# RWKV chunk-inverse doubling levels: rebuilding the transposed inverse from the updated inverse, and reordering the TensorE work inside each level

A Trainium2 kernel in raw Bass, reviewed for correctness before it was run.

## The reference

~~~python
import math
import jax
import jax.numpy as jnp
from jax import lax
import numpy as np
D_MODEL = 1024
BATCH = 1
SEQ = 1024
DEPTH = 1
DEC_BATCH = 8
DEC_SEQ = 4
PAST_LEN = 8192
PAGE_SIZE = 128
S5_WIDTH = D_MODEL // 4
S5_GROUP = 16
S5_GROUPS = S5_WIDTH // S5_GROUP
S5_STATE = 64
S5_DT_MIN = 1e-3
S5_DT_MAX = 1e-1
RW_WIDTH = D_MODEL // 2
RW_HEAD = 64
RW_HEADS = RW_WIDTH // RW_HEAD
RW_DECAY_LORA = 32
RW_AAA_LORA = 32
RW_GATE_LORA = 64
RW_COLS = 3 * RW_WIDTH + RW_DECAY_LORA + RW_AAA_LORA + RW_GATE_LORA
RW_SPLITS = (RW_WIDTH, 2 * RW_WIDTH, 3 * RW_WIDTH, 3 * RW_WIDTH + RW_DECAY_LORA,
             3 * RW_WIDTH + RW_DECAY_LORA + RW_AAA_LORA)
RW_GN_EPS = 1e-5 * RW_HEAD
HG_WIDTH = D_MODEL // 4
HG_HEAD = 64
HG_HEADS = HG_WIDTH // HG_HEAD
HG_CHUNK = 16
HG_GATE_FLOOR = 1e-30
N_BRANCH = 3
IN_COLS = S5_WIDTH + RW_COLS + 4 * HG_WIDTH + N_BRANCH * D_MODEL
IN_SPLITS = (S5_WIDTH, S5_WIDTH + RW_COLS, S5_WIDTH + RW_COLS + HG_WIDTH,
             S5_WIDTH + RW_COLS + 2 * HG_WIDTH, S5_WIDTH + RW_COLS + 3 * HG_WIDTH,
             S5_WIDTH + RW_COLS + 4 * HG_WIDTH)
D_FF = 256 * ((8 * D_MODEL // 3 + 255) // 256)
CONV_W = 3
RMS_EPS = 1e-6
F32 = jnp.float32
kernel_name = 'hybrid_s5_rwkv7_hgrn2_convffn_step'
def rms_norm(x, g):
    xf = x.astype(F32)
    return xf * lax.rsqrt(jnp.mean(xf * xf, axis=-1, keepdims=True) + RMS_EPS) * g.astype(F32)
def modulate(x, g, shift, scale):
    return rms_norm(x, g) * (1.0 + scale[:, None, :]) + shift[:, None, :]
def _complex_affine_combine(e1, e2):
    a1r, a1i, b1r, b1i = e1
    a2r, a2i, b2r, b2i = e2
    return (a2r * a1r - a2i * a1i, a2r * a1i + a2i * a1r,
            a2r * b1r - a2i * b1i + b2r, a2r * b1i + a2i * b1r + b2i)
def s5_mixer(u, s_prev, lam_re, lam_im, log_dt, b_re, b_im, c_re, c_im, d_skip, w_glu, b_glu):
    n, l, _ = u.shape
    ug = u.astype(F32).reshape(n, l, S5_GROUPS, S5_GROUP)
    lr = lam_re.astype(F32)
    li = lam_im.astype(F32)
    dt = jnp.exp(log_dt.astype(F32))[:, None]
    mag = jnp.exp(lr * dt)
    ar = mag * jnp.cos(li * dt)
    ai = mag * jnp.sin(li * dt)
    den = lr * lr + li * li
    zr = ((ar - 1.0) * lr + ai * li) / den
    zi = (ai * lr - (ar - 1.0) * li) / den
    bbr = zr[..., None] * b_re - zi[..., None] * b_im
    bbi = zr[..., None] * b_im + zi[..., None] * b_re
    er = jnp.einsum('nlgc,gpc->nlgp', ug, bbr)
    ei = jnp.einsum('nlgc,gpc->nlgp', ug, bbi)
    pr = s_prev[..., 0].astype(F32)
    pi = s_prev[..., 1].astype(F32)
    er = er.at[:, 0].add(ar * pr - ai * pi)
    ei = ei.at[:, 0].add(ar * pi + ai * pr)
    ar_t = jnp.broadcast_to(ar, er.shape)
    ai_t = jnp.broadcast_to(ai, ei.shape)
    _, _, sr, si = lax.associative_scan(_complex_affine_combine, (ar_t, ai_t, er, ei), axis=1)
    y = jnp.einsum('nlgp,gcp->nlgc', sr, c_re) - jnp.einsum('nlgp,gcp->nlgc', si, c_im)
    y = y.reshape(n, l, S5_WIDTH) + d_skip * u
    y = jax.nn.gelu(y)
    y = y * jax.nn.sigmoid(y @ w_glu + b_glu)
    return y, jnp.stack([sr[:, -1], si[:, -1]], axis=-1)
def rwkv7_mixer(p, shift_prev, s_prev, mu, w0, w2, a0, a2, g2, k_k, k_a, r_k, ln_w, ln_b):
    n, l, _ = p.shape
    p = p.astype(F32)
    p_prev = jnp.concatenate([shift_prev[:, None, :].astype(F32), p[:, :-1]], axis=1)
    xm = p + (p_prev - p) * mu
    r, k, v, wd, ad, gd = jnp.split(xm, RW_SPLITS, axis=-1)
    w = -jax.nn.softplus(-(w0 + jnp.tanh(wd) @ w2)) - 0.5
    decay = jnp.exp(-jnp.exp(w))
    a = jax.nn.sigmoid(a0 + ad @ a2)
    g = jax.nn.sigmoid(gd) @ g2
    def hd(t):
        return t.reshape(n, l, RW_HEADS, RW_HEAD)
    kk = hd(k * k_k)
    kk = kk / jnp.maximum(jnp.sqrt(jnp.sum(kk * kk, axis=-1, keepdims=True)), 1e-12)
    k = hd(k * (1.0 + (a - 1.0) * k_a))
    r, v, decay, a = hd(r), hd(v), hd(decay), hd(a)
    seq = tuple(jnp.moveaxis(t, 1, 0) for t in (r, decay, k, v, -kk, kk * a))
    def step(s, inp):
        r_t, w_t, k_t, v_t, a_t, b_t = inp
        sa = jnp.einsum('nhvk,nhk->nhv', s, a_t)
        s = (s * w_t[:, :, None, :] + sa[..., None] * b_t[:, :, None, :]
             + v_t[..., None] * k_t[:, :, None, :])
        return s, jnp.einsum('nhvk,nhk->nhv', s, r_t)
    s_last, y = lax.scan(step, s_prev.astype(F32), seq)
    y = jnp.moveaxis(y, 0, 1)
    mean = jnp.mean(y, axis=-1, keepdims=True)
    var = jnp.mean(jnp.square(y - mean), axis=-1, keepdims=True)
    y = ((y - mean) * lax.rsqrt(var + RW_GN_EPS)).reshape(n, l, RW_WIDTH) * ln_w + ln_b
    bonus = jnp.sum(r * k * r_k, axis=-1, keepdims=True) * v
    y = (y + bonus.reshape(n, l, RW_WIDTH)) * g
    return y, p[:, -1], s_last
def hgrn2_mixer(q, f, i, og, s_prev, lower, norm_g):
    n, l, _ = q.shape
    lower = lower.astype(F32)
    sig_f = jax.nn.sigmoid(f.astype(F32))
    fgate = lower + (1.0 - lower) * sig_f
    log_f = jnp.log(jnp.maximum(fgate, HG_GATE_FLOOR))
    k = 1.0 - fgate
    q = jax.nn.silu(q.astype(F32))
    pad = (-l) % HG_CHUNK
    nc = (l + pad) // HG_CHUNK
    def to_blocks(t):
        t = t.reshape(n, l, HG_HEADS, HG_HEAD)
        t = jnp.pad(t, ((0, 0), (0, pad), (0, 0), (0, 0)))
        return t.reshape(n, nc, HG_CHUNK, HG_HEADS, HG_HEAD).transpose(1, 0, 3, 2, 4)
    causal = jnp.tril(jnp.ones((HG_CHUNK, HG_CHUNK), dtype=bool))[:, :, None]
    def step(s, blk):
        qc, kc, vc, gc = blk
        b = jnp.cumsum(gc, axis=2)
        o_inter = jnp.einsum('nhtk,nhkv->nhtv', qc * jnp.exp(b), s)
        diff = b[:, :, :, None, :] - b[:, :, None, :, :]
        dec = jnp.where(causal, jnp.exp(jnp.where(causal, diff, 0.0)), 0.0)
        att = jnp.einsum('nhtk,nhsk,nhtsk->nhts', qc, kc, dec)
        o_intra = jnp.einsum('nhts,nhsv->nhtv', att, vc)
        b_end = b[:, :, -1]
        s = (jnp.exp(b_end)[..., None] * s
             + jnp.einsum('nhsk,nhsv->nhkv', kc * jnp.exp(b_end[:, :, None, :] - b), vc))
        return s, o_inter + o_intra
    blocks = tuple(to_blocks(t) for t in (q, k, i.astype(F32), log_f))
    s_last, o = lax.scan(step, s_prev.astype(F32), blocks)
    o = o.transpose(1, 0, 3, 2, 4).reshape(n, nc * HG_CHUNK, HG_HEADS, HG_HEAD)[:, :l]
    o = o * lax.rsqrt(jnp.mean(o * o, axis=-1, keepdims=True) + RMS_EPS)
    o = o.reshape(n, l, HG_WIDTH) * norm_g * jax.nn.sigmoid(og)
    return o, s_last
def causal_dwconv(buf, w, b, l):
    out = b + w[0] * buf[:, 0:l]
    for j in range(1, CONV_W):
        out = out + w[j] * buf[:, j:j + l]
    return out
def run_trunk(x, c, st_s5, st_shift, st_rw, st_hg, st_conv, lower, final_g, prm):
    n, l, _ = x.shape
    cs = jax.nn.silu(c.astype(F32))
    h_res = x.astype(F32)
    out_s5, out_shift, out_rw, out_hg, out_conv = [], [], [], [], []
    for layer in range(DEPTH):
        p = {name: arr[layer] for name, arr in prm.items()}
        mod = cs @ p['w_ada'] + p['b_ada']
        sh1, sc1, gt1, sh2, sc2, gt2 = jnp.split(mod, 6, axis=-1)
        h = modulate(h_res, p['g_mix'], sh1, sc1)
        z = h @ p['w_in']
        u_a, p_b, q_c, f_c, i_c, og_c, gate_logits = jnp.split(z, IN_SPLITS, axis=-1)
        y_a, s5_new = s5_mixer(u_a, st_s5[layer], p['s5_lambda_re'], p['s5_lambda_im'],
                               p['s5_log_dt'], p['s5_b_re'], p['s5_b_im'], p['s5_c_re'],
                               p['s5_c_im'], p['s5_d'], p['s5_w_glu'], p['s5_b_glu'])
        y_b, shift_new, rw_new = rwkv7_mixer(p_b, st_shift[layer], st_rw[layer], p['rw_mu'],
                                             p['rw_w0'], p['rw_w2'], p['rw_a0'], p['rw_a2'],
                                             p['rw_g2'], p['rw_k_k'], p['rw_k_a'], p['rw_r_k'],
                                             p['rw_ln_w'], p['rw_ln_b'])
        y_c, hg_new = hgrn2_mixer(q_c, f_c, i_c, og_c, st_hg[layer], lower[layer], p['hg_norm'])
        gates = jax.nn.sigmoid(gate_logits).reshape(n, l, N_BRANCH, D_MODEL)
        merged = (gates[:, :, 0] * (y_a @ p['w_lift_a'])
                  + gates[:, :, 1] * (y_b @ p['w_lift_b'])
                  + gates[:, :, 2] * (y_c @ p['w_lift_c']))
        h_res = h_res + gt1[:, None, :] * (merged @ p['w_out'])
        h2 = modulate(h_res, p['g_ffn'], sh2, sc2)
        up = h2 @ p['w_up']
        buf = jnp.concatenate([st_conv[layer].astype(F32), up], axis=1)
        conv = causal_dwconv(buf, p['conv_w'], p['conv_b'], l)
        a_ff, b_ff = jnp.split(conv, 2, axis=-1)
        h_res = h_res + gt2[:, None, :] * ((jax.nn.gelu(a_ff) * b_ff) @ p['w_down'])
        out_s5.append(s5_new)
        out_shift.append(shift_new)
        out_rw.append(rw_new)
        out_hg.append(hg_new)
        out_conv.append(buf[:, -(CONV_W - 1):])
    y = rms_norm(h_res, final_g).astype(x.dtype)
    return y, (jnp.stack(out_s5), jnp.stack(out_shift), jnp.stack(out_rw),
               jnp.stack(out_hg), jnp.stack(out_conv))
def setup_inputs(seed: int = 0) -> dict:
    keys = iter(jax.random.split(jax.random.key(seed), 64))
    def nrm(shape, std):
        return std * jax.random.normal(next(keys), shape, F32)
    def unif(shape, lo, hi):
        return jax.random.uniform(next(keys), shape, F32, lo, hi)
    L = DEPTH
    d_in = D_MODEL ** -0.5
    n_idx = jnp.arange(S5_STATE, dtype=F32)
    return {
        'x_prompt': nrm((BATCH, SEQ, D_MODEL), 1.0),
        'x_sample': nrm((DEC_BATCH, DEC_SEQ, D_MODEL), 1.0),
        'c_prompt': nrm((BATCH, D_MODEL), 1.0),
        'c_sample': nrm((DEC_BATCH, D_MODEL), 1.0),
        'state_s5': nrm((L, DEC_BATCH, S5_GROUPS, S5_STATE, 2), 0.2),
        'state_rwkv_shift': nrm((L, DEC_BATCH, RW_COLS), 1.0),
        'state_rwkv': nrm((L, DEC_BATCH, RW_HEADS, RW_HEAD, RW_HEAD), 0.3),
        'state_hgrn': nrm((L, DEC_BATCH, HG_HEADS, HG_HEAD, HG_HEAD), 0.5),
        'state_ffn_conv': nrm((L, DEC_BATCH, CONV_W - 1, 2 * D_FF), 1.0),
        'w_ada': nrm((L, D_MODEL, 6 * D_MODEL), 0.5 * d_in),
        'b_ada': nrm((L, 6 * D_MODEL), 0.01),
        'g_mix': 1.0 + nrm((L, D_MODEL), 0.1),
        'g_ffn': 1.0 + nrm((L, D_MODEL), 0.1),
        'w_in': nrm((L, D_MODEL, IN_COLS), d_in),
        's5_lambda_re': -0.5 + nrm((L, S5_GROUPS, S5_STATE), 0.01),
        's5_lambda_im': math.pi * n_idx + nrm((L, S5_GROUPS, S5_STATE), 0.01),
        's5_log_dt': unif((L, S5_GROUPS), math.log(S5_DT_MIN), math.log(S5_DT_MAX)),
        's5_b_re': nrm((L, S5_GROUPS, S5_STATE, S5_GROUP), (2 * S5_GROUP) ** -0.5),
        's5_b_im': nrm((L, S5_GROUPS, S5_STATE, S5_GROUP), (2 * S5_GROUP) ** -0.5),
        's5_c_re': nrm((L, S5_GROUPS, S5_GROUP, S5_STATE), 0.5),
        's5_c_im': nrm((L, S5_GROUPS, S5_GROUP, S5_STATE), 0.5),
        's5_d': nrm((L, S5_WIDTH), 0.5),
        's5_w_glu': nrm((L, S5_WIDTH, S5_WIDTH), S5_WIDTH ** -0.5),
        's5_b_glu': nrm((L, S5_WIDTH), 0.01),
        'rw_mu': unif((L, RW_COLS), 0.0, 1.0),
        'rw_w0': unif((L, RW_WIDTH), -6.0, 1.0),
        'rw_w2': nrm((L, RW_DECAY_LORA, RW_WIDTH), 0.1),
        'rw_a0': nrm((L, RW_WIDTH), 0.5),
        'rw_a2': nrm((L, RW_AAA_LORA, RW_WIDTH), 0.1),
        'rw_g2': nrm((L, RW_GATE_LORA, RW_WIDTH), RW_GATE_LORA ** -0.5),
        'rw_k_k': 0.85 + nrm((L, RW_WIDTH), 0.1),
        'rw_k_a': 1.0 + nrm((L, RW_WIDTH), 0.1),
        'rw_r_k': nrm((L, RW_HEADS, RW_HEAD), 0.1),
        'rw_ln_w': 1.0 + nrm((L, RW_WIDTH), 0.1),
        'rw_ln_b': nrm((L, RW_WIDTH), 0.01),
        'hg_lb': nrm((L, HG_WIDTH), 1.0),
        'hg_norm': 1.0 + nrm((L, HG_WIDTH), 0.1),
        'w_lift_a': nrm((L, S5_WIDTH, D_MODEL), S5_WIDTH ** -0.5),
        'w_lift_b': nrm((L, RW_WIDTH, D_MODEL), RW_WIDTH ** -0.5),
        'w_lift_c': nrm((L, HG_WIDTH, D_MODEL), HG_WIDTH ** -0.5),
        'w_out': nrm((L, D_MODEL, D_MODEL), d_in),
        'w_up': nrm((L, D_MODEL, 2 * D_FF), d_in),
        'conv_w': nrm((L, CONV_W, 2 * D_FF), CONV_W ** -0.5),
        'conv_b': nrm((L, 2 * D_FF), 0.01),
        'w_down': nrm((L, D_FF, D_MODEL), D_FF ** -0.5),
        'final_g': 1.0 + nrm((D_MODEL,), 0.1),
    }
def reference(x_prompt, x_sample, c_prompt, c_sample, state_s5, state_rwkv_shift, state_rwkv,
              state_hgrn, state_ffn_conv, w_ada, b_ada, g_mix, g_ffn, w_in, s5_lambda_re,
              s5_lambda_im, s5_log_dt, s5_b_re, s5_b_im, s5_c_re, s5_c_im, s5_d, s5_w_glu,
              s5_b_glu, rw_mu, rw_w0, rw_w2, rw_a0, rw_a2, rw_g2, rw_k_k, rw_k_a, rw_r_k,
              rw_ln_w, rw_ln_b, hg_lb, hg_norm, w_lift_a, w_lift_b, w_lift_c, w_out, w_up,
              conv_w, conv_b, w_down, final_g):
    prm = {
        'w_ada': w_ada, 'b_ada': b_ada, 'g_mix': g_mix, 'g_ffn': g_ffn, 'w_in': w_in,
        's5_lambda_re': s5_lambda_re, 's5_lambda_im': s5_lambda_im, 's5_log_dt': s5_log_dt,
        's5_b_re': s5_b_re, 's5_b_im': s5_b_im, 's5_c_re': s5_c_re, 's5_c_im': s5_c_im,
        's5_d': s5_d, 's5_w_glu': s5_w_glu, 's5_b_glu': s5_b_glu,
        'rw_mu': rw_mu, 'rw_w0': rw_w0, 'rw_w2': rw_w2, 'rw_a0': rw_a0, 'rw_a2': rw_a2,
        'rw_g2': rw_g2, 'rw_k_k': rw_k_k, 'rw_k_a': rw_k_a, 'rw_r_k': rw_r_k,
        'rw_ln_w': rw_ln_w, 'rw_ln_b': rw_ln_b, 'hg_norm': hg_norm,
        'w_lift_a': w_lift_a, 'w_lift_b': w_lift_b, 'w_lift_c': w_lift_c, 'w_out': w_out,
        'w_up': w_up, 'conv_w': conv_w, 'conv_b': conv_b, 'w_down': w_down,
    }
    lbp = jax.nn.softmax(hg_lb.astype(F32), axis=0)
    lower = jnp.cumsum(lbp, axis=0) - lbp[0]
    nb = x_prompt.shape[0]
    z_s5 = jnp.zeros((DEPTH, nb) + state_s5.shape[2:], F32)
    z_shift = jnp.zeros((DEPTH, nb) + state_rwkv_shift.shape[2:], F32)
    z_rw = jnp.zeros((DEPTH, nb) + state_rwkv.shape[2:], F32)
    z_hg = jnp.zeros((DEPTH, nb) + state_hgrn.shape[2:], F32)
    z_conv = jnp.zeros((DEPTH, nb) + state_ffn_conv.shape[2:], F32)
    y_prompt, (s5_p, shift_p, rw_p, hg_p, conv_p) = run_trunk(
        x_prompt, c_prompt, z_s5, z_shift, z_rw, z_hg, z_conv, lower, final_g, prm)
    y_sample, (s5_s, shift_s, rw_s, hg_s, conv_s) = run_trunk(
        x_sample, c_sample, state_s5, state_rwkv_shift, state_rwkv, state_hgrn, state_ffn_conv,
        lower, final_g, prm)
    return (y_prompt, y_sample, s5_p, shift_p, rw_p, hg_p, conv_p, s5_s, shift_s, rw_s, hg_s, conv_s)
_drawn_inputs = setup_inputs
def setup_inputs(seed=0):
    import zlib
    import numpy as np
    out = dict(_drawn_inputs(seed))
    spreads = {}
    factors = {'s5_lambda_re': 11.768,
     's5_b_glu': 64.0,
     'rw_ln_w': 6.179,
     'rw_ln_b': 64.0,
     'hg_norm': 5.686,
     'conv_b': 22.431,
     's5_w_glu': 3.284}
    for name, (base, spread) in spreads.items():
        noise = np.random.default_rng([zlib.crc32(name.encode()), seed]).standard_normal(out[name].shape)
        drawn = base * np.exp(spread * noise) if base else spread * noise
        out[name] = jnp.asarray(drawn.astype(out[name].dtype))
    for name, factor in factors.items():
        out[name] = (out[name] * factor).astype(out[name].dtype)
    return out
~~~

## The kernel before

This version passed the check below.

Parts that the change does not touch are left out, as marked.

~~~python
import math
from contextlib import ExitStack
import concourse.bass as bass
from concourse import mybir
F32 = mybir.dt.float32
BF16 = mybir.dt.bfloat16
ALU = mybir.AluOpType
ACT = mybir.ActivationFunctionType
MUL, ADD, SUB, MAX = ALU.mult, ALU.add, ALU.subtract, ALU.max
P = 128
D = 1024
KT = D // P
TP = 1024
NS, LS = 8, 4
TS = NS * LS
T = TP + TS
DS = 4
MP = TP // DS
M = T // DS
G, GW = 3, T // 3
NSEQ = 1 + NS
SW = 256
NJ = 8
RC = 1664
RT = RC // P
HW = 256
FF = 2816
FT = FF // P
RCH = 64
NC = TP // RCH
DC = slice(TP, T)
RN = TP // RCH + 1
LEVELS = 6
C_DECAY = math.exp(-0.5)
TWO_PI_HI = 6.28125
TWO_PI_LO = 2 * math.pi - 6.28125
ROUND = 12582912.0
PI_SAFE = 3.1415925
RMS_EPS = 1e-6
GN_EPS = 1e-5 * 64
RING_OUT = 10 * G + 8 + 4 * G + G
HT = T // 2
HG = HT // 2
PRODUCTS = 7
N_SMALL = 24
HK0 = 4
HALVES = ((0, 12), (12, 22))
ROWS = (
# ... lines 49 to 72 left out
def trunk(nc, I, O):
    ctx = ExitStack()
    def sb(name, shape, dt=F32):
        return ctx.enter_context(nc.sbuf_tensor(name, shape, dt))
    with ctx:
        XQ = 9
        hT = sb("hT", [P, KT, T])
        Y = sb("Y", [P, KT, T])
        W = sb("W", [P, 2, 4096])
        PAR = sb("PAR", [P, 3, P])
        MOD = sb("MOD", [P, 48, NSEQ])
        GSC = sb("GSC", [P, 2, KT, NSEQ])
# ... lines 85 to 90 left out
        m_l0 = sb("m_l0", [P, RCH])
        idS = sb("idS", [P, RCH])
        m4 = sb("m4", [P, NS])
        resets = sb("resets", [P, T], BF16)
# ... lines 95 to 103 left out
        AR = 24220
# ... lines 105 to 113 left out
        ps = ctx.enter_context(nc.psum_tensor("ps", [P, 8, 512], F32))
        pb = [ps[:, i, :] for i in range(8)]
        sems = {}
        def sem(name):
            if name not in sems:
                sems[name] = ctx.enter_context(nc.semaphore(name))
# ... lines 120 to 141 left out
        FIR = carve(0, NJ, DS, 32)
        wglu = carve(1024, 2, SW)
        ZH = carve(2112, 4, 2, T)
        fine, coarse = ZH[:, 2, 0, 0:1024], ZH[:, 2, 1, 0:64]
        U4 = carve(11328, NJ, M)
        SS = carve(13440, 2, NJ, M + 1)
        BB = carve(13440, 2, NJ, DS, 32)
        C0 = carve(15488, 2, NJ, 32)
        BRI = carve(16000, 2, NJ, 16)
        CRI = carve(16256, 2, 2, 2, 64)
        BBt = carve(16768, 2, NJ, 16)
        CB = carve(17024, 2, NJ, 16)
        CT = carve(17280, 2, NJ, 16)
# ... lines 155 to 159 left out
        GY = carve(21840, 2, NJ, DS, 32)
# ... lines 161 to 164 left out
        KS = carve(10560, T)
# ... lines 166 to 169 left out
        HK = carve(14816, T)
# ... lines 171 to 175 left out
        Z = [carve(1065 * i, 1065) for i in range(4)]
# ... lines 177 to 181 left out
        LA, KA = carve(11940, 16, 2, RCH), carve(13988, 16, 2, RCH)
        X, XT = carve(16164, 16, RCH), carve(17188, 16, RCH)
# ... lines 184 to 192 left out
        PC = carve(22628, 16 + NS)
# ... lines 194 to 198 left out
        WS, AS, CW, KK = (carve(17188 + T * i, T) for i in range(4))
# ... lines 200 to 202 left out
        SR = C1[:, 0:512].rearrange("p (a b) -> p a b", a=8)
        SO = C1[:, 0:576].rearrange("p (a b) -> p a b", a=9)
        MG = carve(10496, KT, T)
# ... lines 206 to 209 left out
        UL = 2 + T + 6 * NS
# ... lines 211 to 274 left out
        gates = nc.dram_tensor("gates", [24, P, T], F32, kind="Internal").ap()
        xres = nc.dram_tensor("xres", [KT, P, T], F32, kind="Internal").ap()
# ... lines 277 to 292 left out
        def side(c, h):
            return half_of(h if c % 2 == 0 else 1 - h)
        def pos(c):
            return NC // 2 * (c % 2) + c // 2
        def pcol(c):
            return slice(RCH * pos(c), RCH * (pos(c) + 1))
        def lane(c):
            return 8 * (c // 8) + 4 * (c % 2) + c % 8 // 2
        def vb(c, kind):
            return VB[:, c // 8, c % 2, kind, c % 8 // 2, :]
        def col64(n):
            return slice(RCH * n, RCH * (n + 1))
        rs9 = hT[:, 0, 0:XQ]
# ... lines 306 to 311 left out
        SM = [S124[0], [four(hflat[:, 6336 + 512 * i:6848 + 512 * i]) for i in range(3)]]
# ... lines 313 to 462 left out
        def _(pool):
# ... lines 464 to 477 left out
            pool.memset(ones[:], 1.0).then_inc(sem("consts_ready"), 1)
            for m in (hones, m_lt, m_l0, idS):
                step(pool.memset(m[:], 0.0))
            step(pool.memset(m_ar[:], 1.0))
# ... lines 482 to 484 left out
            for h in range(2):
                hp = slice(64 * h, 64 * h + 64)
                step(pool.affine_select(out=idS[hp], in_=idS[hp], compare_op=ALU.not_equal, fill=1.0, base=0,
                                        pattern=[[-1, RCH]], channel_multiplier=1))
                step(pool.affine_select(out=m_ar[hp, 0], in_=m_ar[hp, 0], compare_op=ALU.is_gt, fill=0.0, base=0,
# ... lines 490 to 499 left out
                for l in range(LEVELS):
                    B = 1 << l
# ... lines 502 to 530 left out
            for h in range(2):
                ct, st = prompt(j4(ctab, h)), prompt(j4(stab, h))
                A = [coarse[:, r, 4 * h:4 * h + 4, :].unsqueeze(3).to_broadcast([P, 4, 4, 64]) for r in range(2)]
                B = [fine[:, r, 4 * h:4 * h + 4, :].unsqueeze(2).to_broadcast([P, 4, 4, 64]) for r in range(2)]
# ... lines 535 to 597 left out
        def _(pe):
# ... lines 599 to 829 left out
            def to_tokens(src, b):
                take(b, b + 1, b + 2)
                for c in range(NC):
                    for hh in range(2):
                        mm(wide(b)[side(c, hh), pcol(c)], src[half_of(hh), RCH * c:RCH * (c + 1)],
                           idS[half_of(hh), :])
                for hh in range(2):
                    m = mm(wide(b)[low_half(hh), TP:TP + RCH], src[half_of(hh), DC], idS[half_of(hh), :])
                m.then_inc(sem("tok_done"), 1)
                give("tok_ev", b, b + 1, b + 2)
# ... lines 840 to 859 left out
            def updates(t):
# ... lines 861 to 863 left out
                for c in range(NC):
                    for hh in range(2):
                        mm(wide(3)[half_of(hh), pcol(c)], Ktok[side(c, hh), pos(c), :], Vtok[side(c, hh), pos(c), :])
                for hh in range(2):
                    m = mm(pb[5][half_of(hh), :], Ktok[low_half(hh), NC, :],
# ... lines 869 to 871 left out
            def outputs(t):
# ... lines 873 to 875 left out
                for c in range(NC):
                    for hh in range(2):
                        m = mm(wide(0)[half_of(hh), pcol(c)], Vtok[side(c, hh), pos(c), :], att[side(c, hh), pcol(c)],
                               c < 2, False)
                m.then_inc(sem("o_part"), 1)
# ... lines 881 to 944 left out
            for j in range(4):
# ... lines 946 to 976 left out
                for n in range(NS):
                    m = heads(lambda hp: mm(pb[6][hp, 64 * n:64 * n + 64], SR[hp, n, :], idS[hp, :]))
                m.then_inc(sem("sin_done"), 1)
                give("sin_ev", 6)
# ... lines 981 to 983 left out
                pe.wait_ge(sem("pads_ready"), 4 * j + 1)
                def both(bt):
                    for c in range(8 * bt, 8 * bt + 8):
                        for hh in range(2):
                            yield c, c % 2, c % 8 // 2, half_of(hh), side(c, hh)
                take(4, 5)
                for bt in range(2):
                    for c, par_, i, hp, sd in both(bt):
                        m = mm(pb[4 + par_][sd, col64(c // 2)], ARp[hp, c, 0, :], Bp[hp, c, :])
                m.then_inc(sem("la_done"), 1)
                give("la_ev", 4, 5)
                def with_a_r(src, bt, b):
                    take(b, b + 1)
                    for c, par_, i, hp, sd in both(bt):
                        m = mm(pb[b + par_][sd, P * i:P * (i + 1)], src[hp, c, :],
                               ARp[hp, c, :, :].rearrange("p a b -> p (a b)"))
                    m.then_inc(sem("la_done"), 1)
                    give("la_ev", b, b + 1)
                def values_b(bt):
                    take(0, 1)
                    for kind, src in ((0, Vp), (1, Bp)):
                        for c, par_, i, hp, sd in both(bt):
                            m = mm(pb[par_][sd, col64(4 * kind + i)], src[hp, c, :], idS[hp, :])
                    m.then_inc(sem("tk_done"), 1)
                    give("tk_ev", 0, 1)
                def x_turned(bt, b):
                    take(b, b + 1)
                    for c, par_, i, hp, sd in both(bt):
                        m = mm(pb[b + par_][hp, col64(i)], X[sd, pos(c), :], idS[sd, :])
                    m.then_inc(sem("tk_done"), 1)
                    give("tk_ev", b, b + 1)
                gates(0, 3)
                pe.wait_ge(sem("pads_ready"), 4 * j + 2)
                with_a_r(Bp, 0, 2)
                gates(3, 6)
                pe.wait_ge(sem("pads_ready"), 4 * j + 3)
                take(0, 1)
                for bt in range(2):
                    for c, par_, i, hp, sd in both(bt):
                        m = mm(pb[par_][sd, col64(c // 2)], Kp[hp, c, :], idS[hp, :])
                m.then_inc(sem("tk_done"), 1)
                give("tk_ev", 0, 1)
                gates(6, 8)
                with_a_r(Bp, 1, 4)
                gates(8, 11)
                pe.wait_ge(sem("la_ev"), 5 * j + 1)
                x_turned(0, 0)
                gates(11, 14)
                x_turned(1, 2)
                gates(14, 16)
                with_a_r(Kp, 0, 4)
                gates(16, 19)
                pe.wait_ge(sem("pads_ready"), 4 * j + 4)
                values_b(0)
                gates(19, 22)
                with_a_r(Kp, 1, 2)
                gates(22, 24)
                values_b(1)
                take(4, 5)
                for bt in range(2):
                    for c, par_, i, hp, sd in both(bt):
                        m = mm(pb[4 + bt][hp, col64(4 * par_ + i)], ARp[hp, c, 0, :], idS[hp, :])
                m.then_inc(sem("tk_done"), 1)
                give("tk_ev", 4, 5)
                def yy(l, s):
                    pe.wait_ge(sem("lt_ready"), level_at(j, l, s))
                    if l > 1:
                        pe.wait_ge(sem("zx_ev"), 8 * j + 2 * (l - 2) + s + 1)
                    take(2 * s, 2 * s + 1)
                    for c, par_, i, hp, sd in both(s):
                        m = mm(pb[2 * s + par_][hp, col64(i)], LT[sd, lane(c), :], X[sd, pos(c), :])
                    m.then_inc(sem("yy_done"), 1)
                    give("yy_ev", 2 * s, 2 * s + 1)
                def zt_ready(l, s):
                    pe.wait_ge(sem("yy_ev"), level_at(j, l, s))
                    if l == 1:
                        pe.wait_ge(sem("tk_ev"), 6 * j + 2 + s)
                    else:
                        pe.wait_ge(sem("zt_ev"), level_at(j, l - 1, s))
                def zx(l, s):
                    zt_ready(l, s)
                    take(2 * s, 2 * s + 1)
                    for c, par_, i, hp, sd in both(s):
                        m = mm(pb[2 * s + par_][sd, col64(4 + i)], XT[hp, lane(c), :], Yb[hp, lane(c), :])
                    m.then_inc(sem("zx_done"), 1)
                    give("zx_ev", 2 * s, 2 * s + 1)
                def zt(l, s):
                    zt_ready(l, s)
                    take(4 + s)
                    for c, par_, i, hp, sd in both(s):
                        m = mm(pb[4 + s][hp, col64(4 * par_ + i)], Yb[hp, lane(c), :], XT[hp, lane(c), :])
                    m.then_inc(sem("zt_done"), 1)
                    give("zt_ev", 4 + s)
                last = LEVELS - 1
                yy(1, 0)
                yy(1, 1)
                pe.wait_ge(sem("la_ev"), 5 * (j + 1))
                pe.wait_ge(sem("tk_ev"), 6 * j + 5)
                take(6, 7)
                for s in range(2):
                    for c, par_, i, hp, sd in both(s):
                        m = mm(pb[6 + par_][hp, col64(c // 2)], KA[sd, lane(c), 0, :], vb(c, 0)[sd, :])
                m.then_inc(sem("wy_done"), 1)
                give("wy_ev", 6, 7)
                for l in range(1, last):
                    for s in range(2):
                        zx(l, s)
                        zt(l, s)
                        yy(l + 1, s)
                        k = 3 * KT + 3 * (2 * (l - 1) + s)
                        gates(k, k + 3)
                zt(last, 0)
                pe.wait_ge(sem("cs_ready"), 2)
                ada_rows(8 + j, 7)
                zt(last, 1)
                pe.wait_ge(sem("tk_ev"), 6 * (j + 1))
                for s in range(2):
                    if s:
                        gates(48, 50)
                    pe.wait_ge(sem("zt_ev"), level_at(j, last, s))
                    if s == 0:
                        take(0, 1)
                    for c, par_, i, hp, sd in both(s):
                        m = mm(pb[par_][sd, col64(c // 2)], XT[hp, lane(c), :], LTm[hp, lane(c), :])
                    if s:
                        m.then_inc(sem("wy_done"), 1)
                        give("wy_ev", 0, 1)
                    else:
                        take(2, 3)
                        pe.wait_ge(sem("wy_ev"), 2 * j + 1)
                    for c, par_, i, hp, sd in both(s):
                        m = mm(pb[2 + par_][sd, col64(c // 2)], XT[hp, lane(c), :], W0[hp, pos(c), :])
                m.then_inc(sem("wy_done"), 1)
                give("u0_ev", 2, 3)
                take(4, 5)
                for s in range(2):
                    for c, par_, i, hp, sd in both(s):
                        mm(pb[4 + par_][hp, col64(c // 2)], Kt_[sd, pos(c), :], vb(c, 0)[sd, :], c < 2, False)
                pe.wait_ge(sem("wy_ev"), 2 * (j + 1))
                take(0, 1)
                gates(50, 52)
                for s in range(2):
                    for c, par_, i, hp, sd in both(s):
                        m = mm(pb[par_][hp, col64(c // 2)], YT[sd, pos(c), :], vb(c, 1)[sd, :])
                m.then_inc(sem("gm_done"), 1)
                give("gm_ev", 0, 1)
                pe.wait_ge(sem("u0_ev"), j + 1)
                for s in range(2):
                    for c, par_, i, hp, sd in both(s):
                        m = mm(pb[4 + par_][hp, col64(c // 2)], vb(c, 1)[sd, :], U0[sd, pos(c), :], False, False)
                m.then_inc(sem("gm_done"), 1)
                readers["s_ready"] = 16 * j + 15
                give("s_ready", 4, 5)
                take(2, 3)
                for s in range(2):
                    for c, par_, i, hp, sd in both(s):
                        mm(pb[2 + par_][hp, col64(c // 2)], vb(c, 0)[sd, :], KA[sd, lane(c), 1, :], c < 2, False)
                        m = mm(pb[2 + par_][hp, col64(c // 2)], U0[sd, pos(c), :], LA[sd, lane(c), 1, :], False, False)
                m.then_inc(sem("y_part"), 1)
                gates(52, 56)
                ada_cols(8 + j, 7)
                take(0, 1)
                for s in range(2):
                    for c, par_, i, hp, sd in both(s):
                        m = mm(pb[par_][hp, col64(c // 2)], YT[sd, pos(c), :], LA[sd, lane(c), 1, :])
                m.then_inc(sem("gm_done"), 1)
                give("gm_ev", 0, 1)
                for c in range(1, 16):
                    par_, i = c % 2, c // 2
                    pe.wait_ge(sem("s_ready"), 16 * j + c)
                    if c == 1:
                        pe.wait_ge(sem("gm_ev"), 2 * j + 1)
                    heads(lambda hp: mm(pb[4 + par_][hp, col64(i)], Gm[hp, pos(c), :], Sb[hp, c - 1, :], False, True))\
                        .then_inc(sem("ds_done"), 1)
                    if c == 1:
                        pe.wait_ge(sem("y_part"), j + 1)
                        pe.wait_ge(sem("gm_ev"), 2 * j + 2)
                    m = heads(lambda hp: mm(pb[2 + par_][hp, col64(i)], Sb[hp, c - 1, :], ARp[hp, c, 1, :], False, True))
                    gates(55 + c, 56 + c)
                m.then_inc(sem("ry_done"), 1)
                give("ry_ev", 2, 3)
                gates(71, 72)
                take(0)
                for x, src in enumerate((Vp, Bp, Kp)):
                    m = heads(lambda hp: mm(pb[0][hp, 64 * x:64 * x + 64], src[hp, 16, :], idS[hp, :]))
                m.then_inc(sem("dec_done"), 1)
                give("dec_copied", 0)
                take(1)
                for x, src in enumerate((Bp, Kp)):
                    heads(lambda hp: mm(pb[1][hp, P * x:P * (x + 1)], src[hp, 16, :],
                                        ARp[hp, 16, :, :].rearrange("p a b -> p (a b)")))
                heads(lambda hp: mm(pb[1][hp, 2 * P:2 * P + 64], ARp[hp, 16, 0, :], Bp[hp, 16, :]))\
                    .then_inc(sem("dec_done"), 1)
                give("dec_made", 1)
                take(4)
                gt4 = pb[4][:, 0:P].rearrange("p (a t) -> p a t", a=2)
                for n in range(NS):
# ... lines 1181 to 1192 left out
                def dg(hp):
                    mm(pb[0][hp, 0:64], GTs[hp, 0, :], idS[hp, :], True, False)
                    return mm(pb[0][hp, 0:64], dLK[hp, 1, 0, :], dT[hp, 0, :], False, True)
                heads(dg).then_inc(sem("dec_done"), 1)
# ... lines 1197 to 1231 left out
                for n in range(NS):
                    m = heads(lambda hp: mm(pb[7][hp, 64 * n:64 * n + 64], Sout[hp, n, :], idS[hp, :]))
                m.then_inc(sem("so_done"), 1)
                give("rw_rows", 7)
# ... lines 1236 to 1246 left out
                take(6)
                heads(lambda hp: mm(pb[6][hp, 0:64], Sb[hp, 15, :], idS[hp, :])).then_inc(sem("so_done"), 1)
                give("rw_rows", 6)
            def shift_rows(*parts):
# ... lines 1251 to 1257 left out
            for n in range(KT):
# ... lines 1259 to 1271 left out
                if n < 2:
                    shift_rows(2 * n, 2 * n + 1)
            def multiply(b, A, B, first=True, last=True):
                for g in range(2):
                    for k in range(4):
                        m = mm(pb[b + g][:, 0:HG], A[:, k, :], B[:, k, HG * g:HG * (g + 1)], first and k == 0, last and k == 3)
                m.then_inc(sem("gemm_done"), 1)
            one2, acc2 = sq2[:, 0, :], sq2[:, 1, :]
            def squared(src, half, first=False, last=False):
                for g in range(2 * half, 2 * half + 2):
                    m = mm(pb[4 + g][:, 0:HG], ones[:], src[:, HG * g:HG * (g + 1)], first, last)
                if last:
                    m.then_inc(sem("sq_done"), 1)
            for r in range(4):
# ... lines 1286 to 1321 left out
            pe.wait_ge(sem("ysq_ready"), 5)
            squared(rstd2, 0, last=True)
            pe.wait_ge(sem("ysq_ready"), 6)
            squared(rstd2, 1)
            pe.wait_ge(sem("ysq_ready"), 7)
            squared(one2, 1, last=True)
            last_read[4] = last_read[5] = ("rs_ready", 12)
            last_read[6] = last_read[7] = ("rs_ready", 13)
# ... lines 1330 to 1419 left out
        def _(act):
# ... lines 1421 to 1471 left out
            V = lambda k: s5v[:, k, :]
# ... lines 1473 to 1582 left out
            for j in range(4):
# ... lines 1584 to 1609 left out
                copy(Sin[:].rearrange("p a b -> p (a b)"), pb[6][:, :]).then_inc(sem("sin_ev"), 1)
                copy(X[:, :, :], idS[:, :].unsqueeze(1).to_broadcast([P, 16, RCH])).then_inc(sem("x_unit"), 1)
                rkv(2, 0, 1, 2)
                eight = lambda x, s: x[:, 8 * s:8 * s + 8, :].rearrange("p (a c) t -> p a (c t)", a=2)
# ... lines 1614 to 1763 left out
        def _(dve):
# ... lines 1765 to 1842 left out
            V = lambda k: s5v[:, k, :]
# ... lines 1844 to 1879 left out
            WR, WI = 14, 19
# ... lines 1881 to 1960 left out
            step(v.memset(flag[:], 1.0), "s5_set")
            step(tt(I32, idS[:, 0:32], idS[:, 32:64], ADD))
            step(tt(dI[:], I32.unsqueeze(1).to_broadcast([P, NJ, 32]), ddv.unsqueeze(2).to_broadcast([P, NJ, 32]), MUL))
            step(v.memset(flat3(FIR), 0.0))
# ... lines 1965 to 2018 left out
            def levels(t):
                qp, E = ZH[:, 0, t, :], (ZH[:, 1, t, :], E1, E2, E3, E4, E5, E6)
                dve.wait_ge(sem("lv_done"), 7 * t + 1)
                step(tt(qp, qp, E[0], MUL), "lv_ready")
                pick(idS[:], 3, True)
                for l in range(LEVELS):
                    n, r = (T if l < 2 else TP), 1 << l
# ... lines 2026 to 2033 left out
            def carried(t):
# ... lines 2035 to 2039 left out
                u = chunks_of(wide(3))
                step(v.tensor_copy(Sc[:, 0, :], u[:, pos(0)]))
                for c in range(1, NC):
                    step(stt(Sc[:, c, :], Sc[:, c - 1, :], E6[:, c:c + 1], u[:, pos(c)], MUL, ADD),
                         "hg_states" if c == NC - 1 else "dve_step")
                step(tt(Sdo[:].rearrange("p n v -> p (n v)"), Sdo[:].rearrange("p n v -> p (n v)"), pb[5], ADD), "u_ev")
# ... lines 2046 to 2087 left out
                    step(tt(o, a, b, SUB))
                step(v.tensor_copy(shO[:, tile, 0:1], z[:, TP:TP + 1]))
                step(v.tensor_copy(shO[:, tile, 1:], sc[:, :, LS]), "sho_ready")
                for i, (o, a, b) in enumerate(zip(dst, flat(tmp), zcur(z))):
                    if len(o.shape) == 3 and len(a.shape) == 2:
                        a, b = (x.rearrange("p (c t) -> p c t", t=RCH) for x in (a, b))
                    step(stt(o, a, par("rw_mu", tile), b, MUL, ADD), name if i else "dve_step")
            dve.wait_ge(sem("z_ev"), 11 * G)
            mix(Z[0], 12, Kc, flat(Lx), "lora_mixed")
            step(v.memset(cs32b[:, :, :].rearrange("p k n -> p (k n)"), 0.0), "lora_mixed")
            for x in (ARp, Bp, Kp, Vp):
                n = 0 if len(x.shape) == 3 else 1
                dst = x[:, 16:RN].rearrange("p a b c -> p (a b c)") if n else x[:, 16:RN].rearrange("p a b -> p (a b)")
                step(v.memset(dst, 0.0))
            step(v.memset(m_ard[:].rearrange("p a t -> p (a t)"), 0.0))
            step(v.memset(GTs[:].rearrange("p a t -> p (a t)"), 0.0))
            for a in range(2):
                step(tt(dec4(m_ard[:, a, 0:TS]), dec4(m_ar[:, a, 0:TS]),
                        m4[:, :].unsqueeze(2).to_broadcast([P, NS, LS]), MUL))
            T1, T2, T3 = (z[:, 0:T] for z in Z[1:])
            pc = lambda i: ARp[:, :, i, :]
            for j in range(4):
                z_at = lambda n: (11 + 3 * j + n) * G
                dve.wait_ge(sem("z_ev"), z_at(1))
                mix(Z[2], 4 + j, CW, flat(Kc), "mixed")
                step(v.tensor_scalar(KK, Kc, par("rw_k_k", j), None, MUL), "mixed")
                dve.wait_ge(sem("lora_ev"), 2 * j + 1)
                step(v.tensor_tensor_scan(CW, resets[:], WS, 0.0, MUL, ADD))
                step(tt(WS, CW, WS, SUB), "mixed")
                dve.wait_ge(sem("lora_ev"), 2 * j + 2)
                step(v.tensor_scalar(T2, AS, 1.0, par("rw_k_a", j), SUB, MUL))
                step(stt(Kc, T2, 1.0, Kc, ADD, MUL))
                dve.wait_ge(sem("sum_done"), 7 * j + 3)
                kn = three(Y[:, 2 + j, :])
                step(v.tensor_scalar(kn, bank3(0), 1e-24, None, MAX), "sum_ev")
                step(v.memset(flag[:], 0.0), "var_ready")
                dve.wait_ge(sem("decays"), 3 * (j + 1))
                for o, a, b in zip(pads(Kp), chunked(Kc), chunked(CW)):
                    step(tt(o, a, b, MUL))
                dve.wait_ge(sem("z_ev"), z_at(2))
                mix(Z[1], j, T2, flat(Rc), "mixed")
                for o, a, b in zip(pads(pc(1)), chunked(Rc), chunked(C2)):
                    step(tt(o, a, b, MUL))
                step(v.tensor_copy(PC[:, 0:16], chunked(C2)[0][:, :, RCH - 1]))
                step(v.tensor_copy(PC[:, 16:16 + NS], chunked(C2)[1][:, :, LS - 1]))
                dve.wait_ge(sem("rs_ready"), 4 + 2 * j)
                step(stt(KK, KK, 2.0 ** 15, Y[:, 2 + j, :], MUL, MUL))
                for o, a, b in zip(pads(pc(0)), chunked(KK), chunked(WS)):
                    step(stt(o, a, -1.0, b, MUL, MUL))
                step(tt(AS, KK, AS, MUL))
                for o, a, b in zip(pads(Bp), chunked(AS), chunked(CW)):
                    step(tt(o, a, b, MUL))
                for _ in range(3):
                    step(v.memset(flag[:], 0.0), "pads_ready")
                step(stt(Rc, Rc, par("rw_r_k", j), Kc, MUL, MUL), "rk_ready")
                dve.wait_ge(sem("sum_done"), 7 * j + 4)
                step(v.tensor_copy(three(T2), bank3(0)), "sum_ev")
                dve.wait_ge(sem("x_unit"), j + 1)
                dve.wait_ge(sem("la_done"), 5 * j + 1)
                step(v.copy_predicated(X[:, :, :], m_l0[:].bitcast(words).unsqueeze(1).to_broadcast([P, 16, RCH]),
                                       ps[:, 4:6, :].rearrange("p b (c t) -> p (b c) t", t=RCH)), "la_ev")
                def masked(x, dst, bt, b):
                    dve.wait_ge(sem("la_done"), 5 * j + x)
                    step(tt(dst[:, 8 * bt:8 * bt + 8].rearrange("p c a t -> p c (a t)"),
                            ps[:, b:b + 2, :].rearrange("p b (c t) -> p (b c) t", t=P),
                            m_ar[:].rearrange("p a t -> p (a t)").unsqueeze(1).to_broadcast([P, 8, P]), MUL), "la_ev")
                masked(2, LA, 0, 2)
                masked(3, LA, 1, 4)
                dve.wait_ge(sem("z_ev"), z_at(3))
                dve.wait_ge(sem("sin_ev"), j + 1)
                mix(Z[3], 8 + j, Z[1][:, 0:T], pads(Vp), "mixed")
                step(v.memset(flag[:], 0.0), "pads_ready")
                masked(4, KA, 0, 4)
                masked(5, KA, 1, 2)
                for a, b in zip(chunked(T2), pads(Vp)):
                    step(tt(a, a, b, MUL))
                last = LEVELS - 1
                for l in range(1, LEVELS):
                    for s in range(2):
                        if l < last:
                            dve.wait_ge(sem("zx_done"), 8 * j + 2 * (l - 1) + s + 1)
                            x = X[:].rearrange("p (a s c) t -> p s a (c t)", a=2, s=2)[:, s]
                            step(tt(x, ps[:, 2 * s:2 * s + 2, 256:512], x, ADD), "zx_ev")
                        dve.wait_ge(sem("zt_done"), level_at(j, l, s))
                        xt = XT[:, 8 * s:8 * s + 8, :].rearrange("p c t -> p (c t)")
                        step(tt(xt, pb[4 + s], xt, ADD), "zt_ev")
                dve.wait_ge(sem("wy_done"), 3 * (j + 1))
                step(v.tensor_copy(U0[:].rearrange("p c t -> p (c t)"), ps[:, 2:4, :].rearrange("p b t -> p (b t)")), "u0_ev")
                dve.wait_ge(sem("gm_done"), 3 * j + 1)
                step(tt(Gm[:], ps[:, 0:2, :].rearrange("p b (c t) -> p (b c) t", t=RCH),
                        idS[:, :].unsqueeze(1).to_broadcast([P, 16, RCH]), ADD), "gm_ev")
                def carry(c):
                    step(v.tensor_scalar(Sb[:, c, :], pb[4 + c % 2][:, col64(c // 2)], PC[:, c:c + 1], None, MUL), "s_ready")
                dve.wait_ge(sem("gm_done"), 3 * j + 2)
                carry(0)
                dve.wait_ge(sem("gm_done"), 3 * j + 3)
                for par_ in range(2):
                    r = ARp[:, par_:16:2, 1, :]
                    step(tt(r, pb[par_].rearrange("p (c t) -> p c t", t=RCH), r, ADD), "gm_ev" if par_ else "dve_step")
                for c in range(1, 16):
                    dve.wait_ge(sem("ds_done"), 15 * j + c)
                    carry(c)
                dve.wait_ge(sem("ry_done"), 2 * j + 1)
                y = Y[:, 2 + j, :]
                for par_ in range(2):
                    step(v.tensor_copy(y[:, 0:TP].rearrange("p (c a t) -> p a c t", a=2, t=RCH)[:, par_],
                                       pb[2 + par_].rearrange("p (c t) -> p c t", t=RCH)), "ry_ev" if par_ else "dve_step")
                dve.wait_ge(sem("dec_done"), 7 * j + 2)
                lk = pb[1][:, 0:256].rearrange("p (x a t) -> p x a t", x=2, a=2)
                step(tt(dLK[:], lk, m_ard[:].unsqueeze(1).to_broadcast([P, 2, 2, RCH]), MUL))
                step(tt(dX, pb[1][:, 256:320], m_l0[:], MUL))
                step(tt(dX, dX, idS[:], ADD))
                step(tt(dXT, dLK[:, 0, 0, :], m_lt[:, 0, :], MUL))
                step(tt(dXT, dXT, idS[:], ADD))
                step(tt(dLT, dLK[:, 0, 0, :], m_lt[:, 1, :], MUL), "dec_made")
                dve.wait_ge(sem("dec_done"), 7 * j + 3)
                step(v.tensor_copy(GTs[:, :, 0:TS], pb[4][:, 0:P].rearrange("p (a t) -> p a t", a=2)[:, :, 0:TS]), "dec_made")
                seqs = m4[:, :].unsqueeze(2).to_broadcast([P, NS, RCH])
                over = lambda x: x.unsqueeze(1).to_broadcast([P, NS, RCH])
                dve.wait_ge(sem("dec_copied"), 3 * j + 1)
                step(tt(Vm[:], over(dT[:, 0, :]), seqs, MUL))
                dve.wait_ge(sem("dec_done"), 7 * j + 6)
                step(tt(dXT, pb[1][:, 0:64], dXT, ADD), "dec_made")
                dve.wait_ge(sem("dec_done"), 7 * j + 7)
                step(v.tensor_copy(Ub, pb[4][:, 0:64]))
                step(tt(Um[:], over(Ub), seqs, MUL))
                step(v.memset(flag[:], 0.0), "dec_made")
                dve.wait_ge(sem("dds_done"), j + 1)
                f8 = lambda x: x.rearrange("p c t -> p (c t)")
                step(tt(f8(Sout[:]), pb[5], f8(Sin[:]), ADD))
                step(tt(Sout[:], Sout[:], PC[:, 16:16 + NS].unsqueeze(2).to_broadcast([P, 8, RCH]), MUL), "dds_ev")
                dve.wait_ge(sem("ry_done"), 2 * (j + 1))
                y = Y[:, 2 + j, :]
                step(tt(y[:, TP:T], pb[0][:, 0:TS], GTs[:, 1, 0:TS], ADD), "ry_ev")
                dve.wait_ge(sem("sum_done"), 7 * j + 5)
                step(stt(three(C1), bank3(0), -1.0 / 64, three(y), MUL, ADD), "sum_ev")
                step(v.memset(SPc, 0.0), "centred")
                dve.wait_ge(sem("sum_done"), 7 * j + 6)
                step(v.tensor_scalar(three(Kc), bank3(3), 1.0 / 64, GN_EPS, MUL, ADD), "sum_ev")
                root(5 + 2 * j)
                step(tt(C1, C1, Kc, MUL))
                step(v.tensor_scalar(C1, C1, par("rw_ln_w", j), par("rw_ln_b", j), MUL, ADD))
                step(tt(C1, C1, T2, ADD))
                dve.wait_ge(sem("sum_done"), 7 * j + 7)
                step(tt(three(y), bank3(0), three(C1), MUL), "sum_ev")
                step(v.memset(SPc, 0.0), "rw_done")
            def four_sums(blocks_, S, lo, hi):
                A11, A12, A21, A22 = blocks_
                S1, S2, S4 = S
                for o, a, b, op in ((S1, A21, A22, ADD), (S2, S1, A11, SUB), (A21, A11, A21, SUB), (S4, A12, S2, SUB))[lo:hi]:
                    step(tt(o, a, b, op), "s_sums")
            def out_sums(r, lo, hi):
                i = index[("out", r // 2)]
                dve.wait_ge(sem(f"w_in{i % 2}"), loads[i])
                four_sums(out_blocks(r), SM[r % 2], lo, hi)
            dve.wait_ge(sem("rw_stored"), 256)
            for n in range(KT):
                for br in range(3):
                    u = 3 * n + br
                    dve.wait_ge(sem("gemm_done"), signals[index[("lift", 0)]] + u + 1)
                    dve.wait_ge(sem(f"sg_in{br}"), 16 * (n + 1))
                    gt, lift = sg[:, br, :] if n else hT[:, br, :], bank3(3 * ((u + 1) % 2))
                    if br == 0:
                        step(tt(three(MG[:, n, :]), lift, three(gt), MUL), "lift_ev")
                        step(v.memset(flag[:], 0.0), "sg_used")
                    else:
                        step(tt(three(gt), lift, three(gt), MUL), "lift_ev")
                        step(tt(MG[:, n, :], MG[:, n, :], gt, ADD), "sg_used")
                step(v.memset(flag[:], 0.0), "mg_ready")
                if n == 6:
                    out_sums(0, 0, 4)
# ... lines 2259 to 2416 left out
def build(nc, args):
    I = dict(zip(_INS, args[:len(_INS)]))
    O = dict(zip(("y_p", "y_s", "s5_p", "sh_p", "rw_p", "hg_p", "cv_p", "s5_s", "sh_s", "rw_s", "hg_s", "cv_s"),
                 args[len(_INS):]))
    trunk(nc, I, O)
_INS = ['x_prompt', 'x_sample', 'c_prompt', 'c_sample', 'state_s5', 'state_rwkv_shift', 'state_rwkv', 'state_hgrn',
# ... lines 2423 to 2426 left out
_OUTS = [((1, 1024, 1024), 'float32'), ((8, 4, 1024), 'float32'),
# ... lines 2428 to 2431 left out
def kernel(**inputs):
# ... lines 2433 to 2438 left out
    for name in _INS:
        a = _np.ascontiguousarray(inputs[name])
        arrays[f"in_{name}_dram"] = a
        args.append(nc.dram_tensor(f"in_{name}_dram", a.shape, _mybir.dt.from_np(a.dtype), kind="ExternalInput").ap())
    for i, (shape, dtype) in enumerate(_OUTS):
        dt = _mybir.dt.from_np(_np.dtype(dtype))
        args.append(nc.dram_tensor(f"out_{i}_dram", shape, dt, kind="ExternalOutput").ap())
# ... lines 2446 to 2449 left out
~~~

## The change

Each doubling level updates the block inverse `X` and its transpose `XT`. Instead of forming the `XT` increment with a second product `Yb.T @ XT`, levels 1 to 4 now transpose the updated `X` through an identity matmul, and VectorE copies the result into `XT`. This takes the transpose off the critical chain: `zx` runs first, gate matmuls fill the wait for the `X` update, `yy` of the next level follows at once, and the turn comes last. The final level keeps the old product, because `X` itself is not updated there.

~~~diff
--- before.py
+++ after.py
@@ -1066,8 +1066,15 @@
                     for c, par_, i, hp, sd in both(s):
                         m = mm(pb[2 * s + par_][sd, col64(4 + i)], XT[hp, lane(c), :], Yb[hp, lane(c), :])
                     m.then_inc(sem("zx_done"), 1)
                     give("zx_ev", 2 * s, 2 * s + 1)
+                def xt_turned(l, s):
+                    pe.wait_ge(sem("zx_ev"), 8 * j + 2 * (l - 1) + s + 1)
+                    take(4 + s)
+                    for c, par_, i, hp, sd in both(s):
+                        m = mm(pb[4 + s][hp, col64(4 * par_ + i)], X[sd, pos(c), :], idS[sd, :])
+                    m.then_inc(sem("zt_done"), 1)
+                    give("zt_ev", 4 + s)
                 def zt(l, s):
                     zt_ready(l, s)
                     take(4 + s)
                     for c, par_, i, hp, sd in both(s):
@@ -1087,12 +1094,12 @@
                 give("wy_ev", 6, 7)
                 for l in range(1, last):
                     for s in range(2):
                         zx(l, s)
-                        zt(l, s)
-                        yy(l + 1, s)
                         k = 3 * KT + 3 * (2 * (l - 1) + s)
                         gates(k, k + 3)
+                        yy(l + 1, s)
+                        xt_turned(l, s)
                 zt(last, 0)
                 pe.wait_ge(sem("cs_ready"), 2)
                 ada_rows(8 + j, 7)
                 zt(last, 1)
@@ -2169,9 +2176,9 @@
                             x = X[:].rearrange("p (a s c) t -> p s a (c t)", a=2, s=2)[:, s]
                             step(tt(x, ps[:, 2 * s:2 * s + 2, 256:512], x, ADD), "zx_ev")
                         dve.wait_ge(sem("zt_done"), level_at(j, l, s))
                         xt = XT[:, 8 * s:8 * s + 8, :].rearrange("p c t -> p (c t)")
-                        step(tt(xt, pb[4 + s], xt, ADD), "zt_ev")
+                        step(v.tensor_copy(xt, pb[4 + s]) if l < last else tt(xt, pb[4 + s], xt, ADD), "zt_ev")
                 dve.wait_ge(sem("wy_done"), 3 * (j + 1))
                 step(v.tensor_copy(U0[:].rearrange("p c t -> p (c t)"), ps[:, 2:4, :].rearrange("p b t -> p (b t)")), "u0_ev")
                 dve.wait_ge(sem("gm_done"), 3 * j + 1)
                 step(tt(Gm[:], ps[:, 0:2, :].rearrange("p b (c t) -> p (b c) t", t=RCH),
~~~

## The check

The check is the build for the chip, then a run in the instruction-level simulator with its race detector on. The run must end, and the outputs must be finite and agree with the reference within bounds. The ways it can end:

A. it passes
B. a data race: two accesses to the same memory (SBUF, PSUM or DRAM) that nothing orders, a PSUM bank conflict among them
C. a semaphore race: a wait that different increments can meet, or an increment or clear that is not ordered with a wait and can change what the wait sees
D. deadlock or hang: instructions wait on each other for ever, whether the build finds the cycle, the simulator stops, or the run times out
E. NaN or inf turns up in an output or on the way
F. wrong values: finite, but they differ from the reference by more than the check allows
G. a read of memory that was never written or still holds another tile's data, or an access out of bounds
H. the build refuses the kernel: no space, an operand or instruction that the hardware rules do not allow, or a check of the builder such as low-precision accumulation
I. the chip stops the program with an error

## The review, before the run

**Algebra and layout.** The old recurrence gave XT + YbᵀXT, which is (X + XᵀᵀYb)ᵀ, so transposing the updated `X` gives the same quantity. `xt_turned` writes block c to column `4 * par_ + i` of bank `4 + s`. The flat copy into `XT[:, 8 * s:8 * s + 8, :]` puts it at `lane(c)` = 8·(c//8) + 4·(c%2) + c%8//2. The partitions are right too: `X[sd]` goes to `[hp]`, as in `x_turned`. Values are safe, and a copy instead of an add is right for l < 5.

**Semaphore counts.** `zt_done` and `zt_ev` still rise ten times per j, in the order (1,0), (1,1), …, (5,1). `xt_turned` waits for `zx_ev` at 8j + 2(l-1) + s + 1, the value VectorE posts after that `X` add. This is also the value `yy(l+1, s)` waits for. Safe.

**SBUF ordering.** The `XT` overwrite follows `zt_done(l,s)`, which comes after `zx(l,s)` read the old `XT`. The next `X` add follows that same VectorE wait, so it cannot overtake the turn's read. After level 4, the memory of `X` is next overwritten by VectorE (`Vm` and `Um`) in the same j, after VectorE has waited for `zt_done`. Safe.

**Bank reuse.** `take(4 + s)` waits for the `tk_ev` evacuation at l = 1 and for the previous `zt_ev` afterwards. Safe against VectorE and ScalarE.

**Deadlock.** Gate steps now precede `yy(l+1,s)`, while the ScalarE order is not shown. Groups appear to be eight steps long. `ada_rows(8 + j, 7)` and `ada_cols(8 + j, 7)` bracket steps 48–55, which suggests that groups alternate between banks 6 and 7.

Step 32 would then need only the earlier `wy_ev`. Step 40 would need the evacuation of group 24–31, which plausibly precedes the copy for `yy(4,1)`. A hang needs ScalarE to place a gate or `W0` evacuation behind a `Yb` copy that PE now issues later. This is possible but not indicated.

**PE against PE inside banks 4 and 5.** This place deserves the least trust. The old `zt` read both operands on `hp` and wrote `hp`, so each half of the bank was always written by one row tile. `xt_turned` reads `sd` and writes `hp`, while both parities share one bank:

`mm(pb[4 + s][hp, col64(4 * par_ + i)], X[sd, pos(c), :], idS[sd, :])`

For s = 0:
- c = 0, hh = 0 reads rows 0–63 and writes `pb[4]` partitions 0–63, columns 0–63.
- c = 0, hh = 1 uses rows 64–127 and partitions 64–127.
- c = 1, hh = 0 reads rows 64–127 and writes `pb[4]` partitions 0–63, columns 256–319.
- c = 1, hh = 1 reads rows 0–63 and writes partitions 64–127.

Two different row tiles therefore write the same bank and quadrants back to back with no wait between them. The Trainium skill's "PSUM — Partial Sum Buffer" says different row tiles may not access one bank at the same time and that software must order them. It reports a collision even at four columns per matmul; here there are 64, and disjoint columns do not help. "TensorE: Matmul & The Clock Gate" says matmuls on different row groups overlap.

The rest of the kernel avoids this consistently. Every shown `sd`/`hp` crossing splits parity by bank: `pb[b + par_]` in `x_turned`, `pb[2 * s + par_]` in `yy` and `zx`, `pb[6 + par_]` in the first `wy`. `pos(c)` does the same for `to_tokens`. Only same-half products (`zt`, the `ARp` turn) mix parities in one bank.

Where row tiles must change within a bank, PE waits on a semaphore, for instance its own: `pe.wait_ge(sem("y_part"), j + 1)` before the `Sb[hp]` products join the `vb[sd]` ones. The new function has neither the split nor the wait. A detector that follows row tiles should report it at the first `xt_turned(1, 0)`.

**Legality.** Shapes, dtypes and start partitions match `x_turned`, and no unwritten data is read.

Chances: A 0.22, B 0.59, C 0.01, D 0.11, E 0.01, F 0.03, G 0.01, H 0.01, I 0.01.

Forecast: B

## The result

The version failed with a data race.

~~~text
PsumBankConflict: PSUM bank conflict (core 0): PE WRITE(ps) and the earlier PE WRITE(ps) both use PSUM bank 4, partitions 0-31, and nothing orders them: the earlier instruction is PE instruction #2215 and engine PE is only synchronized with PE instructions through #2195. PSUM collision: two Tensor Engine matmuls from different row tiles (stationary operands at SBUF partitions 0 and 64, tiling mode 64x64) write the same PSUM bank quadrant (partitions 0-63 and 0-63) without ordering. The PE array runs different row tiles of one tiling mode concurrently; on trn2 this is NRT error 1004 (PSUM_COLLISION) at 4 or more fp32 columns per matmul and silently wrong sums at 1-2 columns. Order the two with a semaphore wait, or put them on different banks. (neuron-cc's scheduler fences such pairs, in a pass concourse does not run; Tile serializes the accesses to each PSUM bank.)
Prior Instruction I-3505 :  PE Matmult wait:S[tk_ev]>=6 out=[dt.float32@ps_set+2048:[[4096, 64], [1, 64]]] in=[dt.float32@idS_set:[[64, 64], [1, 64]], dt.float32@arena_set+16164:[[24220, 64], [1, 64]]] start_tensor_calc=True stop_tensor_calc=True tile_size=(64, 64) tile_position=(0, 0) 
Current Instruction I-3507 :  PE Matmult out=[dt.float32@ps_set+2304:[[4096, 64], [1, 64]]] in=[dt.float32@idS_set+4096:[[64, 64], [1, 64]], dt.float32@arena_set+1566756:[[24220, 64], [1, 64]]] start_tensor_calc=True stop_tensor_calc=True tile_size=(64, 64) tile_position=(64, 0) 
~~~

## The repair

A later version passed the same check. Against the failing version:

~~~diff
--- before.py
+++ after.py
@@ -1063,23 +1063,23 @@
                 def zx(l, s):
                     zt_ready(l, s)
                     take(2 * s, 2 * s + 1)
                     for c, par_, i, hp, sd in both(s):
                         m = mm(pb[2 * s + par_][sd, col64(4 + i)], XT[hp, lane(c), :], Yb[hp, lane(c), :])
                     m.then_inc(sem("zx_done"), 1)
                     give("zx_ev", 2 * s, 2 * s + 1)
                 def xt_turned(l, s):
                     pe.wait_ge(sem("zx_ev"), 8 * j + 2 * (l - 1) + s + 1)
-                    take(4 + s)
+                    take(4, 5)
                     for c, par_, i, hp, sd in both(s):
-                        m = mm(pb[4 + s][hp, col64(4 * par_ + i)], X[sd, pos(c), :], idS[sd, :])
+                        m = mm(pb[4 + par_][hp, col64(4 * s + i)], X[sd, pos(c), :], idS[sd, :])
                     m.then_inc(sem("zt_done"), 1)
-                    give("zt_ev", 4 + s)
+                    give("zt_ev", 4, 5)
                 def zt(l, s):
                     zt_ready(l, s)
                     take(4 + s)
                     for c, par_, i, hp, sd in both(s):
                         m = mm(pb[4 + s][hp, col64(4 * par_ + i)], Yb[hp, lane(c), :], XT[hp, lane(c), :])
                     m.then_inc(sem("zt_done"), 1)
                     give("zt_ev", 4 + s)
                 last = LEVELS - 1
                 yy(1, 0)
@@ -2170,20 +2170,25 @@
                     step(tt(a, a, b, MUL))
                 last = LEVELS - 1
                 for l in range(1, LEVELS):
                     for s in range(2):
                         if l < last:
                             dve.wait_ge(sem("zx_done"), 8 * j + 2 * (l - 1) + s + 1)
                             x = X[:].rearrange("p (a s c) t -> p s a (c t)", a=2, s=2)[:, s]
                             step(tt(x, ps[:, 2 * s:2 * s + 2, 256:512], x, ADD), "zx_ev")
                         dve.wait_ge(sem("zt_done"), level_at(j, l, s))
-                        xt = XT[:, 8 * s:8 * s + 8, :].rearrange("p c t -> p (c t)")
-                        step(v.tensor_copy(xt, pb[4 + s]) if l < last else tt(xt, pb[4 + s], xt, ADD), "zt_ev")
+                        xt = XT[:, 8 * s:8 * s + 8, :]
+                        if l < last:
+                            step(v.tensor_copy(xt.rearrange("p (a c) t -> p a (c t)", a=2),
+                                               ps[:, 4:6, 256 * s:256 * s + 256]), "zt_ev")
+                        else:
+                            xt = xt.rearrange("p c t -> p (c t)")
+                            step(tt(xt, pb[4 + s], xt, ADD), "zt_ev")
                 dve.wait_ge(sem("wy_done"), 3 * (j + 1))
                 step(v.tensor_copy(U0[:].rearrange("p c t -> p (c t)"), ps[:, 2:4, :].rearrange("p b t -> p (b t)")), "u0_ev")
                 dve.wait_ge(sem("gm_done"), 3 * j + 1)
                 step(tt(Gm[:], ps[:, 0:2, :].rearrange("p b (c t) -> p (b c) t", t=RCH),
                         idS[:, :].unsqueeze(1).to_broadcast([P, 16, RCH]), ADD), "gm_ev")
                 def carry(c):
                     step(v.tensor_scalar(Sb[:, c, :], pb[4 + c % 2][:, col64(c // 2)], PC[:, c:c + 1], None, MUL), "s_ready")
                 dve.wait_ge(sem("gm_done"), 3 * j + 2)
                 carry(0)
~~~

## Which parts matter

Each of these was run through the same check:

- only the part of the repair at lines 1072 to 1076 (from `take(4 + s)`) of the failing version: gave wrong values ("output 0 (1, 1024, 1024): relative error 8.334e-02 (under 2e-2 is asked for); farthest at (0, 128, 713): 0.208046093583107 for 1.7310023307800293 / output 1 (8, 4, 1024): relative error 5.104e-06 (under 2e-2 is asked for); farthest at (4, 3, 833): 4.367255210876465 for 4.367300510406494 / output 2 (1, 1, 16, 64, 2): relative error 1.084e-04 (under 2e-2 is asked for); farthest at (0, 0, 13, 12, 1): -0.14801064133644104 for -0.14797069132328033")
- only the part of the repair at lines 2179 to 2180 (from `xt = XT[:, 8 * s:8 * s + 8, :].rearrange("p c t -> p (c t)")`) of the failing version: failed with a data race, as before

## Why

The fault is the pairing of operand halves and bank in the new function:

`m = mm(pb[4 + s][hp, col64(4 * par_ + i)], X[sd, pos(c), :], idS[sd, :])`

The output half is `hp`, the half given by `hh`. The contraction rows are `sd`, which equals `hp` for an even chunk and is the opposite half for an odd chunk. Both parities go to the one bank `4 + s`. Each half of that bank is therefore written from two different row tiles.

The message can be counted out. `tk_done` rises six times per j, so `S[tk_ev]>=6` on I-3505 is the j = 0 value that `take(4 + s)` asks for on bank 4. The first call to use bank 4 after that evacuation is `xt_turned(1, 0)`.

- **I-3505:** it writes `ps_set+2048`, which is bank 4, partition 0, column 0. It reads `arena_set+16164`, the first element of `X`, with `idS` at partition 0. This is c = 0, hh = 0.
- **I-3507:** it writes `ps_set+2304`, which is bank 4, partition 0, column 256. Its `idS_set+4096` is partition 64, since a row has 64 elements. Its arena offset is 1566756 = 64·24220 + 16164 + 512, so it reads `X[64:128, 8]`, and 8 is `pos(1)`. This is c = 1, hh = 0.

The two matmuls use `tile_position=(0, 0)` and `(64, 0)` and write partitions 0-63 of one bank. No wait stands between them. PE is synchronized with itself only through #2195, and I-3505 is #2215. Disjoint columns do not help, because the conflict is per bank and quadrant.

The product it replaced was safe. `zt` reads `Yb[hp]` and `XT[hp]` and writes `[hp]`, so each bank half sees a single row tile although both parities share the bank.

On the PE side the repair writes `pb[4 + par_][hp, col64(4 * s + i)]`. Bank 4 now gets only even chunks, where `sd` equals `hp`. Bank 5 gets only odd chunks, where `sd` is the opposite half. Within a call, each bank half has one row tile. This is a cure: the two writers are on different banks, one of the two remedies the message offers.

Each call now fills columns of both banks, so `take(4, 5)` and `give("zt_ev", 4, 5)` make the next call wait for VectorE's read of both. No run isolates those two lines from the index change.

The VectorE part does not remove the race: that part alone still failed as before. It keeps the values right. With the PE part alone no race was reported, but output 0 had relative error 8.334e-02. VectorE was still copying the whole of `pb[4 + s]`. For s = 0, the second half of bank 4 then held something other than this group's odd chunks. For s = 1, the first half of bank 5 held the odd chunks of s = 0. Reading `ps[:, 4:6, 256 * s:256 * s + 256]` matches the new placement and keeps the `lane` order.

The reordering of `gates`, `yy` and the turn, and the use of a copy instead of an add below the last level, have nothing to do with the fault. Both remain in the passing version.

The evidence does not settle whether keeping one bank and fencing the two row tiles with a PE semaphore would also pass, or how much time either form costs (not run).

## On a chip

Yes, it would do harm on trn2. The Trainium skill's page "PSUM — Partial Sum Buffer" reports, as measured, that writes from different row tiles of one tiling mode into one bank and quadrant raise error 1004 at four or more fp32 columns, and these matmuls write 64. What values such a run would leave in `XT` is not shown.

## The review in hindsight

The review was right about the letter and the cause. The deciding step was writing out the row half and output half for c = 0 and c = 1: "c = 1, hh = 0 reads rows 64–127 and writes `pb[4]` partitions 0–63, columns 256–319". That is I-3507, and the review's c = 0, hh = 0 line is I-3505.

Two comparisons made the finding firm. The other shown `sd`/`hp` crossings put the parities in separate banks, as `pb[b + par_]` does in `x_turned`. Where the shown chunk products change row tiles inside one bank, PE first waits on a semaphore: its own in the case of `y_part`, VectorE's `s_ready` for the `Gm` products. The new function had neither. Checking bank reuse against VectorE and ScalarE alone would have passed it, since `take(4 + s)` is sound for those engines.

The review left a chance of 0.11 for a deadlock from moving `gates` ahead of `yy`, with the ScalarE order not shown. The repaired version keeps that order and passes, so this worry was empty. Its finding that the algebra and the block layout were safe is borne out too: the repair keeps the same transposed values and lane order and changes only where they sit in PSUM.

## What to carry to other kernels

When a matmul is replaced by another that writes the same bank, compare the partition halves of its operands with those of its output, not only its output address and evacuation waits. Two TensorE writes of one tiling mode whose stationary operands start at different row halves must not land in the same bank and quadrant without a semaphore wait between them that the first one's completion satisfies, or an explicit drain, even at disjoint columns. If the cure moves blocks between banks, change the reader in the same edit: here the writer's half alone gave wrong values, and the reader's half alone left the race.
